# A change to a kernel

A Trainium2 kernel in raw Bass. Each change is traced through the code before it is run; then its result is given, and at the end why.

## The inputs

From the reference program:

~~~python
D_MODEL = 1024
BATCH = 1
SEQ = 512
DEPTH = 1
N_MEM = 256
XATTN_HEADS = 4
XATTN_HEAD_DIM = D_MODEL // XATTN_HEADS
D_FF = 2816
GLA_HEADS = 4
GLA_DK = 64
GLA_DV = 128
GLA_KEY_W = GLA_HEADS * GLA_DK
GLA_VAL_W = GLA_HEADS * GLA_DV
GATE_RANK = 16
GATE_TAU = 16.0
CHUNK = 64
CONV_W = 512
CONV_K = 3
D_MIX = GLA_VAL_W + CONV_W
EPS = 1e-6
IN_SPLITS = (GLA_KEY_W, GLA_KEY_W, GLA_VAL_W, GLA_VAL_W, GATE_RANK, GATE_RANK,
             CONV_W, CONV_W, CONV_W)
D_IN = sum(IN_SPLITS)
DEPTH_2 = 2
N_MIXERS = 2
N_META = 16
N_HEADS = 16
QK_NOPE_DIM = 64
QK_ROPE_DIM = 32
QK_HEAD_DIM = QK_NOPE_DIM + QK_ROPE_DIM
V_HEAD_DIM = 64
Q_LORA_RANK = 384
KV_LORA_RANK = 256
ROPE_THETA = 10000.0
Q_BLOCK = 128
POOL_WINDOWS = (2, 4, 8, 16)
N_POOL_GROUPS = len(POOL_WINDOWS)
POOL_GROUP_DIM = D_MODEL // N_POOL_GROUPS
CONV_WIDTH = 3
NORM_EPS = 1e-6
N_MLA_LAYERS = len(range(0, DEPTH_2, N_MIXERS))
N_POOL_LAYERS = DEPTH_2 - N_MLA_LAYERS
_drawn_inputs = setup_inputs
def setup_inputs(seed=0):
    out = dict(first_inputs(seed))
    for name, value in second_inputs(seed + 1).items():
        if name != "x":
            out[name + "_2"] = value
    return out
def setup_inputs(seed=0):
    import zlib
    import numpy as np
    out = dict(_drawn_inputs(seed))
    spreads = {}
    factors = {'ffn1_norm': 3.031,
     'gla_norm': 5.481,
     'conv_b': 3.444,
     'xattn_norm': 8.0,
     'mem_norm': 7.861,
     'ffn2_norm': 5.431,
     'ffn_conv_b_2': 5.291}
    for name, (base, spread) in spreads.items():
        noise = np.random.default_rng([zlib.crc32(name.encode()), seed]).standard_normal(out[name].shape)
        drawn = base * np.exp(spread * noise) if base else spread * noise
        out[name] = __import__('jax').numpy.asarray(drawn.astype(out[name].dtype))
    for name, factor in factors.items():
        out[name] = (out[name] * factor).astype(out[name].dtype)
    return out
~~~

## The kernel

This version passes the check below. Parts that the changes do not touch are left out, as marked.

~~~python
from contextlib import ExitStack
import numpy as np
import concourse.bass as bass
from concourse import mybir
F32 = mybir.dt.float32
F32R = mybir.dt.float32r
U32 = mybir.dt.uint32
ALU = mybir.AluOpType
ACT = mybir.ActivationFunctionType
AX = mybir.AxisListType
P = 128
D = 1024
KD = D // P
S1 = 512
META = 16
# ... lines 16 to 21 left out
FT = F // P
PARTS = ((0, 8), (8, 8), (16, 6))
EPS = 1e-6
# ... lines 25 to 36 left out
C_ID, C_ONE, C_MF, C_MB, C_NEG, C_NEGM, C_DUP, C_ROPE, C_COR, C_RST = 0, 128, 256, 384, 512, 640, 656, 784, 1312, 1376
C_END = 1888
GROUP_ROWS = (
# ... lines 40 to 74 left out
class Signal:
    def __init__(self, sem):
        self.sem = sem
        self.order = {}
        self.done = 0
    def declare(self, *keys):
        for k in keys:
            assert k not in self.order, k
            self.order[k] = len(self.order) + 1
    def at(self, key):
        return self.order[key]
    def inc(self, ins, key):
        self.done += 1
        assert self.order[key] == self.done, (key, self.done)
        ins.then_inc(self.sem, 1)
    def wait(self, eng, key):
        eng.wait_ge(self.sem, self.order[key])
class Unit:
    def __init__(self, kt, cols, src, form=None):
        self.kt, self.cols, self.src, self.form = kt, cols, src, form
# ... lines 95 to 103 left out
def program(nc, ctx, A, out):
    def sb(name, shape, dt=F32, scope=ctx):
        return scope.enter_context(nc.sbuf_tensor(name, shape, dt))
    def sem(name):
        return ctx.enter_context(nc.semaphore(name))
    X = sb("X", [P, KD, S2])
# ... lines 110 to 115 left out
    cols = sb("cols", [P, len(GROUP_ROWS), P])
    acc = sb("acc", [P, S2])
    sq = sb("sq", [P, 2, S2])
    ms = sb("ms", [P, S2 + 8])
# ... lines 120 to 127 left out
    ident = const[:, C_ID:C_ID + P]
    ones = const[:, C_ONE:C_ONE + P]
# ... lines 130 to 139 left out
    x_in = sb("x_in", [P, S1 // P, D], scope=start)
# ... lines 141 to 183 left out
    mem_in = sb("mem_in", [P, 2, D], scope=xat)
# ... lines 185 to 194 left out
    xv = sb("xv", [P, 2, D], scope=xat)
# ... lines 196 to 239 left out
    out_tok = sb("out_tok", [P, S1 // P, D], scope=end)
    sb("h_place_end", [P, 16 * S2 - S1 // P * D], scope=end)
    diag = sb("diag", [P, KD, P], scope=end)
    end.close()
    PS = [ctx.enter_context(nc.psum_tensor(f"PS{i}", [P, 2, 512], F32)) for i in range(4)]
# ... lines 245 to 248 left out
    unit_read = sem("unit_read")
    x_hi = sem("x_hi")
    x_lo = sem("x_lo")
    sq_done = sem("sq_done")
    acc_done = sem("acc_done")
    norm_sum = sem("norm_sum")
    norm_ms = sem("norm_ms")
# ... lines 256 to 263 left out
    conv_tap = sem("conv_tap")
    conv_mid = sem("conv_mid")
    conv_done = sem("conv_done")
    post_scaled = sem("post_scaled")
    post_added = sem("post_added")
    const_in = sem("const_in")
# ... lines 270 to 276 stand in the diff
    dve_step = sem("dve_step")
# ... lines 278 to 283 stand in the diff
    act_mix = Signal(sem("act_mix"))
    dve_mix = Signal(sem("dve_mix"))
    pe_x = Signal(sem("pe_x"))
    act_x = Signal(sem("act_x"))
    dve_x = Signal(sem("dve_x"))
    pe_m = Signal(sem("pe_m"))
    job_summed = Signal(sem("job_summed"))
    job_read = Signal(sem("job_read"))
    act_m = Signal(sem("act_m"))
    dve_m = Signal(sem("dve_m"))
    pe_h = Signal(sem("pe_h"))
    act_h = Signal(sem("act_h"))
    dve_h = Signal(sem("dve_h"))
    act_end = Signal(sem("act_end"))
    dve_end = Signal(sem("dve_end"))
# ... lines 299 to 317 left out
    w_in, w_out = A["w_in"][0], A["w_out"][0]
# ... lines 319 to 328 left out
    w_kv, w_q, w_o = A["xattn_w_kv"][0], A["xattn_w_q"][0], A["xattn_w_o"][0]
    xat_units = [straight(tiled(w_kv, KD, P * i, P), KD) for i in range(KD)]
    for hf in range(2):
        xat_units += [straight(w_kv[2 * P * i:2 * P * (i + 1), D + 512 * hf:D + 512 * (hf + 1)]
# ... lines 333 to 335 left out
    w_dqkv, w_uq, w_ukv, w_mo = A["mla_w_dqkv_2"][0], A["mla_w_uq_2"][0], A["mla_w_ukv_2"][0], A["mla_w_o_2"][0]
# ... lines 337 to 345 left out
    w_pool = A["pool_w_group_2"][0]
    pool_units = [straight(w_pool[g].rearrange("(k p) m -> p k m", p=P), 2, 2 * P) for g in range(4)]
    w_cu, w_cd = A["ffn_w_up_2"], A["ffn_w_down_2"]
# ... lines 349 to 353 left out
    phase("ffn1", ffn_units(A["ffn1_w_gate"][0], A["ffn1_w_up"][0], A["ffn1_w_down"][0], 0))
    phase("mix", mix_units)
    phase("xat", xat_units)
    phase("ffn2", ffn_units(A["ffn2_w_gate"][0], A["ffn2_w_up"][0], A["ffn2_w_down"][0], 0))
# ... lines 358 to 380 left out
    def slot_free(act, n):
        if n == XAT_HELD:
            pe_x.wait(act, ("s", 7))
        elif O_OUT + 2 <= n < O_OUT + 5:
            act.wait_ge(unit_summed, O_OUT)
        elif O_OUT + 5 <= n < O_OUT + KD:
            pe_m.wait(act, ("s", MH - 1, 1))
        elif PHASE["cffn0"] <= n < PHASE["cffn0"] + 4:
# ... lines 389 to 414 left out
    def sp_unit(sp, n, it, u):
        if n >= RAW or not (isinstance(it, int) and it == 0):
            sp.wait_ge(lo_done, halves(n, it, 1 - RAW, 0))
        sp.dma_start(raw_view(n, u), u.src(it)).then_inc(raw_loaded[n % RAW], 16)
# ... lines 419 to 443 left out
    def act_hi(act, n, it, u):
# ... lines 445 to 448 left out
        elif n >= SPLIT or not (isinstance(it, int) and it == 0):
            act.wait_ge(unit_summed, later(n, it, 1 - SPLIT))
        for d, r, _ in hi_lo_pieces(n, it, u, 0):
            ins = nc.scalar.activation(d, r, ACT.Copy)
# ... lines 453 to 457 left out
    def hi_to(act, n):
        while hi_next[0] <= min(n, NUNITS - 1):
            act_hi(act, hi_next[0], 0, FLAT[hi_next[0]])
            hi_next[0] += 1
    def psv(pair, blk):
        return PS[pair][:, 0, :] if blk == 1 else PS[pair][:, :, 0:width(blk) // 2]
    def sv(ap, blk):
        return ap if blk == 1 else ap.rearrange("p (c w) -> p c w", c=2)
# ... lines 466 to 470 left out
    def xt(m, blk):
        return X[:, m, S2 - width(blk):S2]
# ... lines 473 to 480 left out
    def pe_unit(pe, n, it, u, ahi, alo, outs, ready=None, cols0=0, signal=True, wait=True, ks=None):
# ... lines 482 to 486 left out
        for k in ks or range(u.kt):
# ... lines 488 to 491 left out
            if ready:
                ready(k)
            c0 = k * u.cols + cols0
# ... lines 495 to 504 left out
    def outs_of(pair, blk):
        return [(PS[pair][:, c, 0:w], c0, w) for c, c0, w in chunks(blk)]
    def pe_norm(pe, s, pair, blk):
        pe.wait_ge(acc_done, KD * s + KD)
        for ps, c, w in outs_of(pair, blk):
            ins = nc.tensor.matmul(ps, ones, acc[:, c:c + w], start=True, stop=True)
        return ins
    def pe_square(pe, s, pair, blk, k):
        pe.wait_ge(sq_done, KD * s + k + 1)
        for ps, c, w in outs_of(pair, blk):
            ins = nc.tensor.matmul(ps, ones, sq[:, k % 2, c:c + w], start=(k == 0), stop=(k == KD - 1))
        ins.then_inc(acc_done, 1)
    def pe_first_unit(pe, n, s, d, blk, free):
        pair = (n + 3) % 4
        if free:
            pe.wait_ge(unit_read, free)
        def ready(k):
            if k:
                pe_square(pe, s, pair, blk, k - 1)
            pe.wait_ge(x_lo, KD * d + k + 1)
        pe_unit(pe, n, 0, FLAT[n], lambda k: hi(k, blk), lambda k: lo(k, blk), outs_of(n % 4, blk), ready)
        pe_square(pe, s, pair, blk, KD - 1)
    def step_link(eng, sm):
        n = [0]
        def link(ins):
            n[0] += 1
            ins.then_inc(sm, 1)
            eng.wait_ge(sm, n[0])
# ... lines 533 to 546 stand in the diff
            with act.Fori(1, count - 1) as it:
                body(it)
        if count > 1:
            body(count - 1)
    def run_loop(eng, count, body):
        body(0)
# ... lines 553 to 557 left out
    def first(it):
        return isinstance(it, int) and it == 0
    def act_split(act, d, m, j, blk, gain):
        nc.scalar.activation(hi_in(d, m, blk), xt(m, blk), ACT.Identity, scale=gain(m)).then_inc(x_hi, 1)
    def act_square(act, s, m, j, src, w):
        if not (static(m) and KD * s + m < 2):
            act.wait_ge(acc_done, m + (KD * s - 1))
        nc.scalar.activation(sq[:, j % 2, 0:w], src, ACT.Square).then_inc(sq_done, 1)
    def dve_split(dve, d, m, blk, gain):
        dve.wait_ge(x_hi, m + (KD * d + 1))
        nc.vector.scalar_tensor_tensor(lo_in(d, m, blk), xt(m, blk), gain(m), hi_in(d, m, blk).bitcast(F32), ALU.mult,
                                       ALU.subtract).then_inc(x_lo, 1)
    def dve_acc(dve, s, m, j, w):
        dve.wait_ge(sq_done, m + (KD * s + 1))
        if static(m) and m == 0:
            nc.vector.tensor_copy(acc[:, 0:w], sq[:, 0, 0:w]).then_inc(acc_done, 1)
        else:
            dve.wait_ge(acc_done, m + KD * s)
            nc.vector.tensor_tensor(acc[:, 0:w], acc[:, 0:w], sq[:, j % 2, 0:w], ALU.add).then_inc(acc_done, 1)
    def act_sqrt(act, s, w):
        act.wait_ge(norm_ms, s + 1)
        act_rsqrt(act, sd[:, 0:w], ms[:, 0:w]).then_inc(norm_sd, 1)
# ... lines 580 to 593 left out
    def dve_norm(dve, link, s, pair, blk, rc=0):
        w = width(blk)
        if s in PE_SUMMED:
            dve.wait_ge(acc_done, KD * (s + 1))
        else:
# ... lines 599 to 605 stand in the diff
    def gain_of(name, index):
        return lambda m: column(name, index, m)
    G_FFN1, G_MIX, G_XAT = gain_of("ffn1_norm", 0), gain_of("mix_norm", 0), gain_of("xattn_norm", 0)
    G_MEM, G_FFN2, G_FIN = gain_of("mem_norm", 0), gain_of("ffn2_norm", 0), gain_of("final_norm", None)
    G_PRE = [gain_of("norm_mix_pre_2", i) for i in range(2)]
    G_POST = [gain_of("norm_mix_post_2", i) for i in range(2)]
# ... lines 612 to 614 left out
    def row_loads():
        loads = []
        for g, group in enumerate(GROUP_ROWS):
            at = 0
            for name, index, n in group:
                v = A[name]
# ... lines 621 to 625 left out
    ROW_LOADS = row_loads()
    ACT_ROWS = 10
    def act_start(act):
        act_log_exp(act)
        act.dma_start(*ROW_LOADS[0]).then_inc(gain_in, 16)
# ... lines 631 to 659 stand in the diff
        for g, n in enumerate(GROUP_SIZES):
            ins = nc.tensor.transpose(PS[g // 4][:, 1, (g % 4) * P:(g % 4) * P + n], rows[0:n, g, :], ident[0:n, 0:n])
        turned.inc(ins, "cols")
    def dve_rows(dve, link):
        turned.wait(dve, "cols")
        for g, n in enumerate(GROUP_SIZES):
            n0 = 0 if g else KD
            ins = nc.vector.tensor_copy(cols[:, g, n0:n], PS[g // 4][:, 1, (g % 4) * P + n0:(g % 4) * P + n])
        ins.then_inc(cols_ready, 1)
        dve.wait_ge(cols_ready, 2)
        pre = column("norm_mix_pre_2", 0, 0, KD)
        x_meta = X[:, :, 0:META]
        link(nc.vector.tensor_tensor(meta_t[:, :, :], x_meta, x_meta, ALU.mult))
        link(nc.vector.tensor_reduce(meta_sq[:, :], meta_t[:, :, :].rearrange("p k t -> p t k"), AX.X, ALU.add))
        nc.vector.tensor_tensor(meta_t[:, :, :], x_meta, pre.to_broadcast([P, KD, META]), ALU.mult).then_inc(cols_ready, 1)
        nc.vector.tensor_tensor(fin_g[:, :], column("final_norm", None, 0, KD), pre, ALU.mult).then_inc(cols_ready, 1)
    def dve_start(dve):
# ... lines 677 to 693 stand in the diff
                    pe_skewed(pe, n)
                    return
                for j in range(4):
                    begin = first(it) and pi == 0
                    if begin and j == 0 and s in PE_SUMMED:
                        pe_first_unit(pe, n, s, d, blk, n)
                        continue
# ... lines 701 to 713 stand in the diff
            run_loop(pe, nt // 2, up)
            n += 2 * nt
            def down(it, n=n, f0=f0, nt=nt):
                steps = [(j, 0, nt) for j in range(4)]
                if first(it) and blk > 1:
                    steps[0:2] = [(0, 0, nt - 1), (1, 0, EARLY), (0, nt - 1, nt), (1, EARLY, nt)]
                for j, k0, k1 in steps:
                    ready = None
                    if first(it) and j == 0:
                        ready = lambda k: pe.wait_ge(hid_lo, inv * FT + f0 + k + 1)
                    pe_unit(pe, n + j, it, FLAT[n + j], lambda k: h_hi[:, k, 0:width(blk)],
                            lambda k: h_lo[:, k, 0:width(blk)], outs_of((n + j) % 4, blk), ready,
# ... lines 726 to 728 left out
    def act_ffn(act, name, blk, inv, s, after):
# ... lines 730 to 732 left out
        for pi, (f0, nt) in enumerate(PARTS):
# ... lines 734 to 746 left out
                    act_hi(act, n + m, 0, FLAT[n + m])
            def up(it, n=n, pi=pi, f0=f0, count=count):
                for a in range(2):
                    g = (inv * FT + f0 + a) + 2 * it
                    soon = blk > 1 and first(it) and pi == 0 and a == 0 and s != S_CF0
# ... lines 752 to 758 stand in the diff
                    act.wait_ge(unit_read, later(n, it, 2 * a + 1))
                    if blk > 1:
                        f = (f0 + a) + 2 * it
                        nc.scalar.activation(g_conv[:, 0:w], g_buf[:, 2:2 + w], ACT.Identity, scale=tap(inv - 2, 2, f),
                                             bias=tap(inv - 2, 3, f)).then_inc(conv_tap, 1)
# ... lines 764 to 771 left out
                    elif not soon:
# ... lines 773 to 778 left out
                    nc.scalar.activation(h_hi[:, a + 2 * it, 0:w], hid[:, 0:w], ACT.Copy).then_inc(hid_hi, 1)
# ... lines 780 to 802 left out
    def dve_ffn(dve, link, name, blk, inv, s, after):
# ... lines 804 to 811 left out
        r = sv(rn[:, 0:w], blk)
        n_down = None
        for pi, (f0, nt) in enumerate(PARTS):
            def up(it, n=n, f0=f0):
                for a in range(2):
                    g = (inv * FT + f0 + a) + 2 * it
                    f = (f0 + a) + 2 * it
                    for b, (buf, cv_) in enumerate(((g_buf, g_conv), (u_buf, u_conv))):
# ... lines 820 to 822 left out
                        nc.vector.tensor_tensor(sv(dst, blk), psv(m % 4, blk), r, ALU.mult).then_inc(unit_read, 1)
# ... lines 824 to 842 left out
                if first(it) and n == 0:
# ... lines 844 to 846 left out
            def down(it, n=n, pi=pi, n_down=n_down):
                for j in range(4):
                    m = j + 4 * it
                    dve.wait_ge(unit_summed, later(n, it, j + 1))
                    ps = psv((n + j) % 4, blk)
                    if pi:
                        dve.wait_ge(unit_read, later(n_down, it, j + 1))
                    if blk == 1:
                        nc.vector.scalar_tensor_tensor(xt(m, 1), ps, 0.5, xt(m, 1), ALU.mult, ALU.add).then_inc(unit_read, 1)
                    elif pi == 0:
                        nc.vector.tensor_copy(sv(M[:, m, 0:w], blk), ps).then_inc(unit_read, 1)
                    else:
                        nc.vector.tensor_tensor(sv(M[:, m, 0:w], blk), ps, sv(M[:, m, 0:w], blk), ALU.add).then_inc(unit_read, 1)
# ... lines 860 to 864 left out
    def pe_post(pe, s, n):
        pe.wait_ge(unit_read, n)
        pe_norm(pe, s, n % 4, 2).then_inc(norm_sum, 1)
    def dve_post(dve, link, i, s, n, gain, d_next=None, g_next=None, blk_next=2):
# ... lines 869 to 888 left out
    def pe_out(pe, s, n):
# ... lines 890 to 899 left out
        pe.wait_ge(acc_done, KD * s + KD)
# ... lines 901 to 907 left out
        for t in OUT_ORDER:
            if t:
                dve_end.wait(pe, ("x_out", t))
            else:
                dve_end.wait(pe, "ms")
# ... lines 913 to 923 left out
    def act_out(act):
        turned.wait(act, ("x_out", 0))
        act_end.inc(nc.scalar.activation(by_half(out_tok[:, 0, :]), PS[pair_of(0)][:, :, :], ACT.Copy), ("x_out", 0))
        dve_end.wait(act, "ms")
        act_end.inc(act_rsqrt(act, sd[:, 0:S1 // P], ms[:, 0:S1 // P]), "root")
    def dve_out(dve, link):
        nt = S1 // P
        for t in (1, 2, 3):
            turned.wait(dve, ("x_out", t))
            dve_end.inc(nc.vector.tensor_copy(by_half(out_tok[:, t, :]), PS[pair_of(t)][:, :, :]), ("x_out", t))
            if t == 1:
                turned.wait(dve, "sums")
                dve_end.inc(nc.vector.tensor_scalar(ms[:, 0:nt], PS[0][:, 0, 0:nt], 1.0 / D, EPS, ALU.mult, ALU.add), "ms")
# ... lines 937 to 939 left out
        for t in OUT_ORDER:
            turned.wait(dve, ("m_out", t))
# ... lines 942 to 960 left out
    def pe_mixer(pe):
        n = PHASE["mix"]
        H, L = (lambda k: hi(k, 1)), (lambda k: lo(k, 1))
        def unit(j, ready=None):
# ... lines 965 to 969 left out
        for t in range(4):
            ins = nc.tensor.matmul(PS[pr_][:, 1, t:t + 1], acc[:, t * P:(t + 1) * P], ones[:, 0:1], start=True, stop=True)
        ins.then_inc(norm_sum, 1)
        unit(1)
        unit(2)
        pe.wait_ge(norm_ms, S_MIX + 1)
# ... lines 976 to 1001 left out
        for i in range(4):
            for t in range(4):
                ins = nc.tensor.transpose(SIDE[i][:, t * P:(t + 1) * P], t3[:, i, t * P:(t + 1) * P], ident)
            pe_mix.inc(ins, ("kt", i))
        for j in range(4):
# ... lines 1007 to 1010 left out
            elif j >= 2:
# ... lines 1012 to 1050 left out
        def output_norm(h):
            act_mix.wait(pe, ("osq", h))
            dve_mix.wait(pe, ("att", 2 if h < 2 else 3))
            pe_mix.inc(nc.tensor.matmul(SIDE[h], ones, osq[h], start=True, stop=True), ("osum", h))
# ... lines 1055 to 1070 left out
        dve_mix.wait(pe, ("oread", 1))
        pe.wait_ge(unit_read, m - 2)
        pe.wait_ge(lo_done, 2 * (m + 2))
        for at in range(KD):
            pe.wait_ge(x_lo, KD * D_MIXO + at + 1)
            for j in range(2):
# ... lines 1077 to 1083 stand in the diff
            if j < 4:
                dve_mix.wait(pe, ("oread", j))
            for k in memory_tiles(j):
                pe_memory(pe, k)
            if j == KD - 1:
                pe_memory_sum(pe)
# ... lines 1090 to 1095 left out
    def pe_memory(pe, k):
# ... lines 1097 to 1099 left out
        for t in range(2):
            ins = nc.tensor.transpose(SIDE[k % 4][:, t * P:(t + 1) * P], mem_in[:, t, k * P:(k + 1) * P], ident)
        pe_x.inc(ins, ("mt", k))
    def pe_memory_sum(pe):
        dve_x.wait(pe, ("macc", KD - 1))
        nc.tensor.matmul(SIDE[3][:, 0:MEM], ones, m_acc[:, :], start=True, stop=True)
        for t in range(2):
            ins = nc.tensor.matmul(SIDE[3][:, MEM + t:MEM + t + 1], m_acc[:, t * P:(t + 1) * P], ones[:, 0:1],
# ... lines 1108 to 1119 left out
    def dve_memory(dve, link, m):
# ... lines 1121 to 1129 left out
        if m == KD - 2:
            pe_x.wait(dve, "msum")
            dve_x.inc(nc.vector.tensor_scalar(m_ms[:, :], SIDE[3][:, 0:MEM + 2], 1.0 / D, EPS, ALU.mult, ALU.add), "mms")
# ... lines 1133 to 1145 left out
    OMS = [ms[:, 0:S1], ms[:, 0:S1], att[:, 0, 0, :], att[:, 1, 0, :]]
    OSD = [sd[:, 0:S1], sd[:, 0:S1], att[:, 0, 1, :], att[:, 1, 1, :]]
    def act_mixer(act):
        n = PHASE["mix"]
        hi_to(act, n + 2)
        dve_mix.wait(act, "gz")
        act.dma_start(gate_w[0:16, 0:256], A["gate_fwd_w"][0]).then_inc(small_in, 16)
        act.dma_start(gate_w[16:32, 256:512], A["gate_bwd_w"][0]).then_inc(small_in, 16)
        act_sqrt(act, S_MIX, S1 + 4)
        hi_to(act, n + 4)
# ... lines 1156 to 1167 left out
        hi_to(act, n + 6)
        dve_mix.wait(act, "scan")
        act_mix.inc(nc.scalar.activation(t3[:, :, :], t1[:, :, :], ACT.Exp, scale=1.0 / 16), "eq")
        hi_to(act, n + 7)
# ... lines 1172 to 1176 left out
        hi_to(act, n + 10)
        for j in range(4):
            hi_to(act, n + 9 + j + 2)
# ... lines 1180 to 1182 left out
        for i in range(4):
            pe_mix.wait(act, ("kt", i))
            act_mix.inc(nc.scalar.activation(kst_tok[:, i, :, :], SIDE[i].rearrange("p (t f) -> p t f", t=4), ACT.Copy),
                        ("ktc", i))
        hi_to(act, n + 18)
        for j in range(4):
            hi_to(act, n + 17 + j + 2)
# ... lines 1190 to 1192 left out
        hi_to(act, n + 23)
# ... lines 1194 to 1199 left out
        def split(h):
            dve_mix.wait(act, ("y", h))
            nc.scalar.activation(hi(h, 1), o_gla[:, h % 2, :], ACT.Copy).then_inc(x_hi, 1)
        hi_to(act, n + 24)
        square(0)
        square(1)
        hi_to(act, n + 25)
# ... lines 1207 to 1209 left out
        hi_to(act, n + 26)
        act.wait_ge(unit_summed, n + W_OUT)
        for j in range(4):
            dve_mix.wait(act, ("c", j))
            nc.scalar.activation(hi(4 + j, 1), cv[:, j, :], ACT.Copy).then_inc(x_hi, 1)
        root(2)
# ... lines 1216 to 1222 stand in the diff
        act_out_units(act, n + W_OUT, S_XAT, beside=lambda m: act_memory(act, m))
    def act_out_units(act, n, s, d=None, gain=None, beside=None):
        for m in range(KD):
            hi_to(act, n + m + 2)
            act.wait_ge(unit_read, n + m + 1)
            if d is not None:
                act_split(act, d, m, m, 1, gain)
            act_square(act, s, m, m, xt(m, 1), S1)
            if beside:
                beside(m)
    def dve_out_units(dve, n, s, d=None, gain=None, beside=None):
        for m in range(KD):
            dve.wait_ge(unit_summed, n + m + 1)
            nc.vector.tensor_tensor(xt(m, 1), PS[(n + m) % 4][:, 0, :], xt(m, 1), ALU.add).then_inc(unit_read, 1)
            if d is not None:
                dve_split(dve, d, m, 1, gain)
            dve_acc(dve, s, m, m, S1)
# ... lines 1240 to 1415 left out
    def pe_xat(pe):
# ... lines 1417 to 1447 left out
        def turn(i):
            dve_x.wait(pe, ("pn", i))
            if i:
                act_x.wait(pe, ("tc", i - 1))
            for mt in range(2):
                ins = nc.tensor.transpose(XT[:, mt * P:(mt + 1) * P], xp[:, i % 3, mt * P:(mt + 1) * P], ident)
            pe_x.inc(ins, ("t", i))
# ... lines 1455 to 1463 left out
        def beside(x):
            if x == 0:
                pe.wait_ge(norm_ms, S_XAT + 1)
# ... lines 1467 to 1471 left out
        def query(j):
            def ready(k):
# ... lines 1474 to 1479 left out
            pe_unit(pe, n + j, 0, FLAT[n + j], H, L, [(XQ[j], 0, S1)], ready, wait=False)
            if j == 0:
                pe.wait_ge(unit_read, n)
                pe_norm(pe, S_XAT, (n + 3) % 4, 1).then_inc(norm_sum, 1)
# ... lines 1484 to 1488 left out
        def out_part(j, ks):
            def ready(k):
# ... lines 1491 to 1493 left out
            pe_unit(pe, n_o + j, 0, FLAT[n_o + j], lambda k: o_hi[:, k, :], lambda k: o_lo[:, k, :], outs_of((n_o + j) % 4, 1),
                    ready, signal=ks[-1] == KD - 1, wait=False, ks=ks)
# ... lines 1496 to 1518 left out
    def act_xat(act):
# ... lines 1520 to 1541 left out
        def upper(h):
            for dt in range(2):
                pe_x.wait(act, ("pv", h, dt))
                nc.scalar.activation(o_hi[:, 2 * h + dt, :], XV[dt], ACT.Copy).then_inc(x_hi, 1)
# ... lines 1546 to 1606 left out
    def act_fin_split(act, m, j):
        if static(m) and m == 0:
            act.wait_ge(cols_ready, 4)
            nc.scalar.activation(XHI[:, :, 0:META], meta_t[:, :, :], ACT.Copy).then_inc(meta_hi, 1)
        nc.scalar.activation(XHI[:, m, META:S2], xt(m, 1), ACT.Identity, scale=fin_gain(m)).then_inc(x_hi, 1)
# ... lines 1612 to 1621 left out
    def act_fin(act):
        for k in range(KD):
            if k == KD // 2:
                hi_to(act, PHASE["mla"] + 2)
            act.wait_ge(acc_done, KD * S_MLA + k - 1)
            nc.scalar.activation(sq[:, k % 2, 0:S1], xt(k, 1), ACT.Square, scale=G_FIN(k)).then_inc(sq_done, 1)
        hi_to(act, PHASE["mla"] + 3)
        act.wait_ge(norm_ms, S_MLA + 1)
        act_rsqrt(act, sd[:, 0:S2], ms[:, 0:S2]).then_inc(norm_sd, 2)
    def dve_fin(dve, link):
        dve.wait_ge(norm_sum, len([x for x in range(S_FIN + 1) if x not in PE_SUMMED]))
        fin_sum = PS[(PHASE["mla"] + 2) % 4][:, 0, :]
        nc.vector.tensor_scalar(fin_ms, fin_sum, 1.0 / D, EPS, ALU.mult, ALU.add).then_inc(norm_ms, 1)
        link(nc.vector.memset(ms[:, 0:META], EPS))
        nc.vector.tensor_copy(acc[:, 0:META], meta_sq[:, :])
        dve.wait_ge(norm_ms, S_FIN + 1)
        link(nc.vector.tensor_scalar(ms[:, META:S2], fin_ms, EPS, None, ALU.mult))
        for k in range(KD):
            dve.wait_ge(sq_done, KD * S_MLA + k + 1)
            to = acc[:, META:S2]
            if k == 0:
                nc.vector.tensor_copy(to, sq[:, 0, 0:S1]).then_inc(acc_done, 1)
            else:
                dve.wait_ge(acc_done, KD * S_MLA + k)
                nc.vector.tensor_tensor(to, to, sq[:, k % 2, 0:S1], ALU.add).then_inc(acc_done, 1)
        dve.wait_ge(norm_sum, len([x for x in range(S_MLA + 1) if x not in PE_SUMMED]))
        nc.vector.scalar_tensor_tensor(two(ms[:, 0:S2]), psv((PHASE["mla"] + 3) % 4, 2), 1.0 / D, two(ms[:, 0:S2]), ALU.mult,
                                       ALU.add).then_inc(norm_ms, 1)
# ... lines 1650 to 1691 left out
    JOBS = FIRST_JOBS + PRE_JOBS + [job for x in range(len(SEQ)) for job in JOB_AT[x]]
# ... lines 1693 to 1700 left out
    def job_bank(job):
        pair, c = bank_at(JOBS.index(job))
# ... lines 1703 to 1782 left out
    def pe_mla(pe):
        n = PHASE["mla"]
        for j in range(6):
            if j == 0:
                pe.wait_ge(meta_lo, 1)
            if j == 2:
                pe.wait_ge(norm_ms, S_FIN + 1)
            if j == 3:
                pe.wait_ge(norm_ms, S_MLA + 1)
            def ready(k, j=j):
                if j == 0:
                    pe.wait_ge(x_lo, KD * D_MLA + k + 1)
                if j == 2 and k == 5:
                    pe_norm(pe, S_MLA, (n + 3) % 4, 2).then_inc(norm_sum, 1)
# ... lines 1797 to 1803 left out
            if j == 0:
                pe.wait_ge(unit_read, n)
                pe_norm(pe, S_FIN, (n + 2) % 4, 1).then_inc(norm_sum, 1)
# ... lines 1807 to 1865 left out
    def pe_out_half(pe, n, j, c, ready=None):
        return pe_unit(pe, n + j, 0, FLAT[n + j], lambda k: hi(k, 2), lambda k: lo(k, 2), outs_of(out_pair(j), 2)[c:c + 1],
                       ready, signal=False, wait=False)
    SUM_PAIR = 2
    def pe_skewed(pe, n):
        def half(j, c, ready):
            return pe_unit(pe, n + j, 0, FLAT[n + j], lambda k: hi(k, 2), lambda k: lo(k, 2),
                           outs_of((n + j) % 4, 2)[c:c + 1], ready, signal=c == 1, wait=False)
        def sums():
            pe.wait_ge(acc_done, KD * (S_MLAP + 1))
            nc.tensor.matmul(PS[SUM_PAIR][:, 1, 0:CW], ones, acc[:, CW:S2], start=True, stop=True).then_inc(norm_sum, 1)
# ... lines 1877 to 1891 left out
        def sum_b(k):
            if k == 4:
                pe.wait_ge(acc_done, KD * (S_CF0 + 1))
                nc.tensor.matmul(PS[SUM_PAIR][:, 1, 0:CW], ones, acc[:, CW:S2], start=True, stop=True).then_inc(norm_sum, 1)
        half(2, 1, sum_b)
        pe.wait_ge(norm_ms, S_CF0 + 1)
# ... lines 1898 to 2071 left out
    def act_mla_out(act, n):
        gain = G_POST[0]
        act.wait_ge(unit_summed, n + 1)
        act.wait_ge(acc_done, KD * S_MLAP)
        act_h.inc(nc.scalar.activation(sq[:, 0, A_HALF], PS[out_pair(0)][:, 0, 0:CW], ACT.Square), ("qa", 0))
        nc.scalar.activation(sq[:, 0, B_HALF], PS[out_pair(0)][:, 1, 0:CW], ACT.Square).then_inc(sq_done, 1)
        nc.scalar.activation(two(M[:, 0, :]), psv(out_pair(0), 2), ACT.Identity, scale=gain(0)).then_inc(unit_read, 1)
# ... lines 2079 to 2086 left out
        def out_b(j):
            act.wait_ge(unit_summed, n + j + 1)
            act.wait_ge(acc_done, KD * S_MLAP + j - 1)
            src = PS[out_pair(j)][:, 1, 0:CW]
            nc.scalar.activation(sq[:, j % 2, B_HALF], src, ACT.Square).then_inc(sq_done, 1)
            nc.scalar.activation(M[:, j, B_HALF], src, ACT.Identity, scale=gain(j)).then_inc(unit_read, 1)
# ... lines 2093 to 2115 left out
        act.wait_ge(norm_ms, S_MLAP + 1)
        act_rsqrt(act, sd[:, B_HALF], ms[:, B_HALF]).then_inc(norm_sd, 1)
        dve_h.wait(act, "msha")
        act_h.inc(act_rsqrt(act, sd[:, A_HALF], ms[:, A_HALF]), "sdha")
        for k in range(KD):
            act.wait_ge(post_added, k + 1)
            nc.scalar.activation(XHI[:, k, B_HALF], X[:, k, B_HALF], ACT.Identity, scale=G_FPRE[0](k)).then_inc(x_hi, 1)
            nc.scalar.activation(SQ_B[k], X[:, k, B_HALF], ACT.Square).then_inc(sq_done, 1)
        act.wait_ge(norm_ms, S_CF0 + 1)
        act_rsqrt(act, sd[:, B_HALF], ms[:, B_HALF]).then_inc(norm_sd, 1)
    def dve_mla(dve, link):
        n = PHASE["mla"]
        R = rn[:, 0:S2]
        for t in range(5):
# ... lines 2130 to 2132 left out
            nc.vector.tensor_tensor(two(cq[:, t % 3, :]), psv((n + t) % 4, 2), two(R), ALU.mult).then_inc(unit_read, 1)
# ... lines 2134 to 2149 left out
        nc.vector.tensor_tensor(two(q4[:, 0, :]), psv((n + 5) % 4, 2), two(R), ALU.mult).then_inc(unit_read, 1)
# ... lines 2151 to 2203 left out
    def dve_mla_out(dve, link):
        def acc_b(s, m, src):
            dve.wait_ge(sq_done, KD * s + m + 1)
            if m == 0:
                nc.vector.tensor_copy(acc[:, B_HALF], src).then_inc(acc_done, 1)
            else:
                dve.wait_ge(acc_done, KD * s + m)
                nc.vector.tensor_tensor(acc[:, B_HALF], acc[:, B_HALF], src, ALU.add).then_inc(acc_done, 1)
# ... lines 2212 to 2248 left out
        dve.wait_ge(norm_sum, len([x for x in range(S_MLAP + 1) if x not in PE_SUMMED]))
        mean(B_HALF, 1).then_inc(norm_ms, 1)
# ... lines 2251 to 2271 left out
        dve.wait_ge(norm_sum, len([x for x in range(S_CF0 + 1) if x not in PE_SUMMED]))
        mean(B_HALF, 1).then_inc(norm_ms, 1)
        dve.wait_ge(norm_sd, S_CF0 + 1)
        root(B_HALF)
    def dve_job(dve, n, job):
# ... lines 2277 to 2282 left out
        elif job.kind == "k":
# ... lines 2284 to 2298 left out
    pool_mixed = Signal(sem("pool_mixed"))
    pool_evac = Signal(sem("pool_evac"))
    pool_mixed.declare(*range(KD))
    pool_evac.declare(*range(0, KD, 2))
# ... lines 2303 to 2308 left out
    def pe_pool(pe):
        n = PHASE["pool"]
        pe.wait_ge(unit_read, n)
        for k in range(KD):
            pe_square(pe, S_POOL, SUMS, 2, k)
# ... lines 2314 to 2328 left out
        pe.wait_ge(norm_ms, S_POOL + 1)
        for m in range(KD):
            pe_square(pe, S_POOLP, SUMS, 2, m)
    def act_pool(act):
        n = PHASE["pool"]
        def evacuate(g):
            act.wait_ge(unit_summed, n + g + 1)
            for m in (2 * g, 2 * g + 1):
                ins = nc.scalar.activation(two(grouped[:, m, :]), psv(m % 3, 2), ACT.Identity,
# ... lines 2338 to 2342 left out
        act_sqrt(act, S_POOL, S2)
        for g in range(4):
            hi_to(act, n + g + 2)
            evacuate(g)
        for m in range(KD):
            pool_mixed.wait(act, m)
            act_square(act, S_POOLP, m, m, M[:, m, :], S2)
    def window_sums(add, a, dst, win):
        src, span, turn = a, 1, 0
        while span < win:
            to, lo_ = dst[turn], 2 * span - 1
            add(to[:, :, lo_:], src[:, :, lo_:], src[:, :, lo_ - span:S2 + 16 - span])
            src, span, turn = to, 2 * span, 1 - turn
# ... lines 2356 to 2361 left out
    def dve_pool(dve, link):
# ... lines 2363 to 2365 left out
        dve.wait_ge(acc_done, KD * (S_POOL + 1))
        nc.vector.tensor_scalar(two(ms[:, 0:S2]), psv(SUMS, 2), 1.0 / D, EPS, ALU.mult, ALU.add).then_inc(norm_ms, 1)
        for k in range(3, KD):
            dve_split(dve, D_POOL, k, 2, G_PRE[1])
        dve.wait_ge(norm_sd, S_POOL + 1)
        newton(link, rn[:, 0:S2], ms[:, 0:S2], rt[:, 0:S2], sd[:, 0:S2])
        for g, win in enumerate(WINDOWS):
# ... lines 2373 to 2376 left out
            src = window_sums(lambda to, a, b: link(nc.vector.tensor_tensor(to, a, b, ALU.add)), pa[:, 2 * g:2 * g + 2, :],
# ... lines 2378 to 2382 left out
                pool_mixed.inc(nc.vector.scalar_tensor_tensor(M[:, k, :], src[:, i, 16:], 1.0 / win, pa[:, k, 16:], ALU.mult,
                                                              ALU.subtract), k)
        pool_mixed.wait(dve, KD - 1)
    @block.sync
    def _(sp):
# ... lines 2388 to 2394 stand in the diff
                for to, v in ROW_LOADS[ACT_ROWS:]:
                    sp.dma_start(to, v).then_inc(rows_in, 16)
                sp.dma_start(const[:, front:], A["const"][:, front:]).then_inc(rest_in, 16)
        for _ in walk(sp, step):
            pass
        for i, t in enumerate(OUT_ORDER):
            sp.wait_ge(out_ready, i + 1)
            sp.dma_start(out[0, t * P:(t + 1) * P, :], out_tok[:, t, :]).then_inc(out_done, 16)
        sp.wait_ge(out_done, 16 * (S1 // P))
# ... lines 2404 to 2412 left out
    def _(act):
        act_start(act)
        act_ffn(act, "ffn1", 1, 0, S_FFN1, lambda m, j: (act_split(act, D_MIX, m, j, 1, G_MIX),
                                                         act_square(act, S_MIX, m, j, xt(m, 1), S1)))
# ... lines 2417 to 2422 left out
        act_post(act, 1, S_CF0P, S_POOL, D_POOL, G_PRE[1])
        act_pool(act)
        act_post(act, 2, S_POOLP, S_CF1, D_CF1, G_FPRE[1], 3)
        act_ffn(act, "cffn1", 3, 3, S_CF1, lambda m, j: (act_square(act, S_CF1P, m, j, M[:, m, 0:S3], S3),
# ... lines 2427 to 2429 left out
    def _(pe):
        pe_start(pe)
        pe_ffn(pe, "ffn1", 1, 0, S_FFN1, D_FFN1)
# ... lines 2433 to 2439 left out
        pe_ffn(pe, "cffn1", 3, 3, S_CF1, D_CF1)
        pe_out(pe, S_CF1P, PHASE["cffn1"] + 68)
    @block.vector
    def _(dve):
        link = step_link(dve, dve_step)
        dve_start(dve)
        dve_ffn(dve, link, "ffn1", 1, 0, S_FFN1, lambda m, j: (dve_split(dve, D_MIX, m, 1, G_MIX),
                                                               dve_acc(dve, S_MIX, m, j, S1)))
# ... lines 2448 to 2452 left out
        dve_ffn(dve, link, "cffn0", 2, 2, S_CF0, lambda m, j: dve_acc(dve, S_CF0P, m, j, S2))
        dve_post(dve, link, 1, S_CF0P, PHASE["cffn0"] + 68, G_FPOST[0])
        dve_pool(dve, link)
        dve_post(dve, link, 2, S_POOLP, 3, G_POST[1], D_CF1, G_FPRE[1], 3)
        dve_ffn(dve, link, "cffn1", 3, 3, S_CF1, lambda m, j: dve_acc(dve, S_CF1P, m, j, S3))
        dve_out(dve, link)
INPUTS = ("x", "mem", "ffn1_norm", "ffn1_w_gate", "ffn1_w_up", "ffn1_w_down", "mix_norm", "w_in", "gate_fwd_w", "gate_fwd_b",
# ... lines 2460 to 2464 left out
def kernel(**inputs):
# ... lines 2466 to 2473 left out
    out = nc.dram_tensor("out_0", (1, S1, D), F32, kind="ExternalOutput").ap()
# ... lines 2475 to 2477 left out
~~~

## The check

Each version is built for the chip and then run in the instruction-level simulator with its race detector on. The run must end, and the outputs must be finite and agree with the reference within bounds. A version can fail by a data race, a semaphore race, a deadlock, NaN or inf, wrong values, a read of memory that it has not written, or a refusal by the build. The simulator fills memory that was never written with NaN and refuses most reads of bytes that still belong to an earlier tile.

## Change 1, to the kernel above

~~~diff
--- before.py
+++ after.py
@@ -270,7 +270,8 @@
     rows_in = sem("rows_in")
     gain_in = sem("gain_in")
     rest_in = sem("rest_in")
-    x_loaded = sem("x_loaded")
+    x_loaded = [sem(f"x_loaded{t}") for t in range(S1 // P)]
+    mem_loaded = sem("mem_loaded")
     meta_loaded = sem("meta_loaded")
     small_in = sem("small_in")
     out_done = sem("out_done")
@@ -278,6 +279,7 @@
     act_step = sem("act_step")
     mla_zero = sem("mla_zero")
     x_ready = Signal(sem("x_ready"))
+    x_ready_act = Signal(sem("x_ready_act"))
     cols_ready = sem("cols_ready")
     turned = Signal(sem("turned"))
     pe_mix = Signal(sem("pe_mix"))
@@ -533,14 +535,15 @@
         return link
     block = ctx.enter_context(nc.Block())
     S_FFN1, S_MIX, S_XAT, S_FFN2, S_FIN, S_MLA, S_MLAP, S_CF0, S_CF0P, S_POOL, S_POOLP, S_CF1, S_CF1P = range(13)
-    PE_SUMMED = (S_FFN1, S_POOL, S_POOLP, S_CF1)
+    PE_SUMMED = (S_POOL, S_POOLP, S_CF1)
     D_FFN1, D_MIX, D_MIXO, D_XAT, D_XATO, D_FFN2, D_MLA, D_CF0, D_POOL, D_CF1 = range(10)
     OUT_ORDER = (1, 2, 3, 0)
-    turned.declare("gain", "meta", *[("x", k) for k in range(KD)], "cols",
+    turned.declare("gain", ("x", 0), ("x", 1), "meta", ("x", 2), ("x", 3, 0), ("x", 3, 1), "cols",
                    ("x_out", 0), ("x_out", 1), ("x_out", 2), "sums", ("x_out", 3), *[("m_out", t) for t in OUT_ORDER])
     act_end.declare(*[("diag", m) for m in range(KD)], ("x_out", 0), "root")
     dve_end.declare(("x_out", 1), "ms", ("x_out", 2), ("x_out", 3))
-    x_ready.declare("meta", *[("x", k) for k in range(KD)])
+    x_ready.declare(("x", 0), "meta", ("x", 2), ("x", 3))
+    x_ready_act.declare(("x", 1), ("x", 3))
     def act_loop(act, count, body):
         body(0)
         if count > 2:
@@ -599,7 +602,8 @@
             dve.wait_ge(norm_sum, len([x for x in range(s + 1) if x not in PE_SUMMED]))
         if rc:
             link(nc.vector.tensor_scalar(ms[:, w:w + rc], PS[pair][:, 1, 0:rc], 1.0 / D, EPS, ALU.mult, ALU.add))
-        nc.vector.tensor_scalar(sv(ms[:, 0:w], blk), psv(pair, blk), 1.0 / D, EPS, ALU.mult, ALU.add).then_inc(norm_ms, 1)
+        total = PS[3][:, 1, :] if s == S_FFN1 else psv(pair, blk)
+        nc.vector.tensor_scalar(sv(ms[:, 0:w], blk), total, 1.0 / D, EPS, ALU.mult, ALU.add).then_inc(norm_ms, 1)
         dve.wait_ge(norm_sd, s + 1)
         w += rc
         newton(link, rn[:, 0:w], ms[:, 0:w], rt[:, 0:w], sd[:, 0:w])
@@ -631,29 +635,54 @@
         act.dma_start(meta_in[:, :], A["meta_tokens_2"]).then_inc(meta_loaded, 16)
         for to, v in ROW_LOADS[1:ACT_ROWS]:
             act.dma_start(to, v).then_inc(rows_in, 16)
-        hi_to(act, 1)
+        turned.wait(act, ("x", 1))
+        x_ready_act.inc(nc.scalar.activation(x_tile(1), x_bank(1), ACT.Copy), ("x", 1))
+        turned.wait(act, ("x", 3, 1))
+        x_ready_act.inc(nc.scalar.activation(x_tile(3)[:, KD // 2:], x_bank(3)[:, KD // 2:], ACT.Copy), ("x", 3))
+        hi_to(act, 0)
         act.wait_ge(cols_ready, 1)
+        x_ready.wait(act, ("x", 3))
         for k in range(KD):
-            x_ready.wait(act, ("x", k))
+            if k == 2:
+                hi_to(act, 1)
+            elif k == KD // 2:
+                x_ready_act.wait(act, ("x", 3))
             act_split(act, D_FFN1, k, k, 1, G_FFN1)
+        for k in range(KD):
+            if k == 2:
+                hi_to(act, 2)
             act_square(act, S_FFN1, k, k, xt(k, 1), S1)
+    def x_tile(t):
+        return X[:, :, META + t * P:META + (t + 1) * P]
+    def x_bank(t):
+        return PS[(t + 2) % 4][:, :, :].rearrange("p c (k t) -> p (c k) t", t=P)
     def pe_start(pe):
+        def turn(t, c):
+            for k in range(c * KD // 2, (c + 1) * KD // 2):
+                ins = nc.tensor.transpose(x_bank(t)[:, k, :], x_in[:, t, k * P:(k + 1) * P], ident)
+            return ins
         pe.wait_ge(const_in, 16)
         pe.wait_ge(gain_in, 16)
         turned.inc(nc.tensor.transpose(PS[0][:, 1, 0:KD], rows[0:KD, 0, :], ident[0:KD, 0:KD]), "gain")
+        for t in range(2):
+            pe.wait_ge(x_loaded[t], 16)
+            turn(t, 0)
+            turned.inc(turn(t, 1), ("x", t))
         pe.wait_ge(meta_loaded, 16)
         for k in range(KD):
             ins = nc.tensor.transpose(PS[1][:, 1, k * META:(k + 1) * META], meta_in[:, k * P:(k + 1) * P],
                                       ident[0:META, 0:META])
         turned.inc(ins, "meta")
-        pe.wait_ge(x_loaded, 16 * (S1 // P))
-        for k in range(KD):
-            if k >= 4:
-                x_ready.wait(pe, ("x", k - 4))
-            for t in range(S1 // P):
-                ins = nc.tensor.transpose(PS[(k + 2) % 4][:, 0, t * P:(t + 1) * P], x_in[:, t, k * P:(k + 1) * P], ident)
-            turned.inc(ins, ("x", k))
-        x_ready.wait(pe, ("x", KD - 1))
+        pe.wait_ge(x_loaded[2], 16)
+        pe.wait_ge(cols_ready, 1)
+        turn(2, 0)
+        turned.inc(turn(2, 1), ("x", 2))
+        pe.wait_ge(x_loaded[3], 16)
+        x_ready.wait(pe, "meta")
+        turned.inc(turn(3, 0), ("x", 3, 0))
+        turned.inc(turn(3, 1), ("x", 3, 1))
+        x_ready.wait(pe, ("x", 3))
+        x_ready_act.wait(pe, ("x", 3))
     def pe_rows(pe):
         pe.wait_ge(rest_in, 16)
         pe.wait_ge(rows_in, 16 * (len(ROW_LOADS) - 1))
@@ -677,17 +706,26 @@
         turned.wait(dve, "gain")
         nc.vector.tensor_copy(cols[:, 0, 0:KD], PS[0][:, 1, 0:KD]).then_inc(cols_ready, 1)
         dve.wait_ge(cols_ready, 1)
+        turned.wait(dve, ("x", 0))
+        x_ready.inc(nc.vector.tensor_copy(x_tile(0), x_bank(0)), ("x", 0))
         turned.wait(dve, "meta")
         x_ready.inc(nc.vector.tensor_copy(X[:, :, 0:META], PS[1][:, 1, 0:KD * META].rearrange("p (k t) -> p k t", k=KD)),
                     "meta")
-        for k in range(KD):
-            turned.wait(dve, ("x", k))
-            x_ready.inc(nc.vector.tensor_copy(xt(k, 1), PS[(k + 2) % 4][:, 0, :]), ("x", k))
+        turned.wait(dve, ("x", 2))
+        x_ready.inc(nc.vector.tensor_copy(x_tile(2), x_bank(2)), ("x", 2))
+        turned.wait(dve, ("x", 3, 0))
+        x_ready.inc(nc.vector.tensor_copy(x_tile(3)[:, 0:KD // 2], x_bank(3)[:, 0:KD // 2]), ("x", 3))
         for k in range(KD):
             dve_split(dve, D_FFN1, k, 1, G_FFN1)
+        for k in range(KD):
+            dve_acc(dve, S_FFN1, k, k, S1)
     EARLY = 3
     def pe_ffn(pe, name, blk, inv, s, d):
         n = PHASE[name]
+        def start_sum(k):
+            if k == 4:
+                pe.wait_ge(acc_done, KD * (S_FFN1 + 1))
+                nc.tensor.matmul(PS[3][:, 1, :], ones, acc[:, 0:S1], start=True, stop=True).then_inc(norm_sum, 1)
         for pi, (f0, nt) in enumerate(PARTS):
             def up(it, n=n, pi=pi):
                 if first(it) and pi == 0 and s == S_CF0:
@@ -701,13 +739,14 @@
                     ready = None
                     if begin and j == 0:
                         ready = lambda k: pe.wait_ge(x_lo, KD * d + k + 1)
-                    if begin and j == 3:
+                    if begin and j == 3 and n:
                         pe.wait_ge(norm_ms, s + 1)
+                    if begin and j == 2 and not n:
+                        ready = start_sum
                     pe_unit(pe, n + j, it, FLAT[n + j], lambda k: hi_in(d, k, blk), lambda k: lo_in(d, k, blk),
                             outs_of((n + j) % 4, blk), ready)
-                    if begin and j == 0:
-                        if n:
-                            pe.wait_ge(unit_read, n)
+                    if begin and j == 0 and n:
+                        pe.wait_ge(unit_read, n)
                         pe_norm(pe, s, (n + 3) % 4, blk).then_inc(norm_sum, 1)
                 if first(it) and pi == 0 and n == 0:
                     pe_rows(pe)
@@ -752,7 +791,7 @@
                     skewed = pi == 0 and s == S_CF0
                     if skewed:
                         ahead(n, 2 * it + a, 0)
-                    else:
+                    elif n or a or not first(it):
                         look(it, n, 2 * a, count)
                     if first(it) and pi == 0 and a == 0 and not skewed:
                         act_sqrt(act, s, w)
@@ -1077,7 +1116,7 @@
                 pe_out_tile(pe, m + j, H, L, 1, at)
             if at == 0:
                 output_norm(3)
-        pe.wait_ge(x_loaded, 16 * (S1 // P + 1))
+        pe.wait_ge(mem_loaded, 16)
         dve_mix.wait(pe, ("oms", 3))
         for j in range(2, KD):
             m = n + W_OUT + j
@@ -1216,7 +1255,7 @@
         split(0)
         split(1)
         square(3)
-        act.dma_start(mem_in[:, :, :], A["mem"][0].rearrange("(t p) d -> p t d", p=P)).then_inc(x_loaded, 16)
+        act.dma_start(mem_in[:, :, :], A["mem"][0].rearrange("(t p) d -> p t d", p=P)).then_inc(mem_loaded, 16)
         split(2)
         root(3)
         split(3)
@@ -2388,7 +2427,7 @@
         front = C_ONE + P
         sp.dma_start(const[:, 0:front], A["const"][:, 0:front]).then_inc(const_in, 16)
         for t in range(S1 // P):
-            sp.dma_start(x_in[:, t, :], A["x"][0, t * P:(t + 1) * P, :]).then_inc(x_loaded, 16)
+            sp.dma_start(x_in[:, t, :], A["x"][0, t * P:(t + 1) * P, :]).then_inc(x_loaded[t], 16)
         def step(sp, n, it, u):
             sp_unit(sp, n, it, u)
             if static(it) and n == RAW - 1:
~~~

### Trace

1. Hunks in order.
- `x_loaded` becomes four semaphores; `mem_loaded` and `x_ready_act` are added.
- `S_FFN1` leaves `PE_SUMMED`; the `turned`, `x_ready` and `x_ready_act` orders are redeclared.
- `dve_norm` reads `PS[3][:, 1, :]` for `S_FFN1`.
- `act_start` copies x tile 1 and half of tile 3, then splits, then squares. `pe_start` transposes by token tile into whole pairs. `dve_start` copies tiles 0, 2 and half of 3, splits, then runs `dve_acc`.
- `pe_ffn` gains `start_sum`, used at unit 2; the `norm_ms` wait and `pe_norm` are limited to n nonzero.
- `act_ffn` skips the first `look` for n = 0.
- Mem load and wait use `mem_loaded`; SP loads use `x_loaded[t]`.

2. Semaphores for loads. Each `x_loaded[t]` gets one +16 from SP and one wait of 16 on PE. `mem_loaded` gets one +16 and one wait of 16. The old shared total 16·5 disappears with its wait. Any further use of `x_loaded` as a single semaphore would sit in unprinted lines; the printed ones are all converted.

3. Signal order. PE increments `turned`: gain 1, x0 2, x1 3, meta 4, x2 5, (x,3,0) 6, (x,3,1) 7, cols 8 in `pe_rows`. This equals the declaration, so the asserts hold. DVE increments `x_ready`: x0 1, meta 2, x2 3, x3 4, as declared. ACT increments `x_ready_act`: x1 1, x3 2. Each semaphore has one incrementing engine, and each engine's increments come in program order.

4. Banks. `x_bank(t)` is `PS[(t+2)%4]`, all 1024 columns: t0 in PS2, t1 in PS3, t2 in PS0, t3 in PS1. `p c (k t)` to `p (c k) t` gives 2·4 groups of 128; c and k merge because the c step is 512 = 4·128. `turn(t, c)` covers k = 4c to 4c+3, one bank each. Gain occupies PS0 half 1, columns 0 to 7; meta occupies PS1 half 1, columns 0 to 127.

5. Does tile 2 overwrite gain too early? PE waits `cols_ready` 1, incremented by the DVE copy of gain from PS0. Closed by `pe.wait_ge(cols_ready, 1)`. Does tile 3 overwrite meta? `x_ready.wait(pe, "meta")` waits for 2, which the meta copy raises. Closed.

6. Bank collisions in tile 3. After `turn(3, 0)` fills PS1 half 0, DVE reads half 0 while PE writes half 1 and ACT then reads `x_bank(3)[:, 4:]`, half 1. These are different banks. DVE reads PS2 while PE writes PS3, then PE writes PS1 meta while ACT reads PS3 and DVE PS2. Tile 2 writes PS0 only. No pair shares a bank.

7. Deadlock in the start. DVE: gain, x0, meta, x2, x3 half. PE needs `cols_ready` before x2 and meta before x3; both come from DVE steps that need only earlier PE transposes. ACT waits for turned 3, then 7, before `cols_ready` 1. PE's final waits are `x_ready` 4 and `x_ready_act` 2, each raised after turned 6 or 7. No cycle. `hi_to(act, 0)` now follows the ACT copies; unit 0 feeds only `pe_ffn`, so nothing in PE's start waits on it. SP's raw loads for n below RAW wait on nothing printed.

8. Who covers every split's read of X? ACT split k reads four tiles: `x_ready.wait(act, ("x", 3))` covers tiles 0, 2 and DVE's half of tile 3. Its own tile 1 and upper half of 3 need completion: the in-order queue does not give this. For k below 4 only tile 1 is at stake, and no explicit wait on `x_ready_act` precedes k = 0. PE's turned 7 gives nothing about tile 1. Does `x_ready` 4 imply it? DVE's tile 3 needs PE's turn(3,0), which depends on `x_loaded[3]` and meta, not on `x_ready_act`. So the explicit chain leaves ACT tile 1 copy to ACT split 0 ordered only by the ACT queue, with several ACT instructions between (the tile 3 copy, and unit 0's pieces in `hi_to(act, 0)`). The Trainium skill's VectorE page says a same-engine read after write is not safe by drain with consecutive instructions, one intervening op removing it; the ScalarE case is named too. Here the intervening copy increments and later ACT waits exist, but none waits on this copy.

9. Is this how the detector would see it? The k = 4 wait, `x_ready_act.wait(act, ("x", 3))`, shows the author treats same-engine reads as needing a wait: it orders the tile 3 half, whose channels k = 4 to 7 are first read there. For tile 1, k = 0 to 3 are read before that wait. Printed kernel code has same-engine links for adjacent steps, such as `link(...)` on DVE and `dve.wait_ge(acc_done, m + KD * s)`. Yet one printed counterexample exists: `dve_fin` writes `acc[:, 0:META]` with no link, and only PE reads it later.

10. Could some other wait on ACT cover tile 1? Between it and split 0 ACT waits `turned` 7, then `hi_to(act, 0)`'s waits, `cols_ready` 1, and `x_ready` 4. `hi_to(act, 0)` waits on raw loading in left-out lines, not on ACT's copy. `turned` 7 from PE: before `turn(3,1)` PE has waited for `x_loaded`, `cols_ready` and `x_ready` meta, all DVE or DMA. None depends on `x_ready_act` 1. DVE never waits on ACT before then. So no semaphore carries tile 1's completion to split 0.

11. Does DVE's split read tile 1 safely? `dve.wait_ge(x_hi, m + 1)` follows ACT's split m, which was issued after the tile 1 copy on a strict FIFO engine whose completion is in order; its semaphore comes after. DVE's own tile 2 and 3 copies: ACT split 0 waited `x_ready` 4 and DVE waited `x_hi`, so the ordering is transitive. Only ACT's own read remains.

12. Squares and accumulation. `act_square` for k ≥ 2 waits `acc_done` k − 1; `dve_acc` raises it per k, reaching 8. sq buffers alternate, and square k waits for accumulation k − 2. All `x_hi` are raised before squares; DVE finishes splits first, so no cycle. `hi_to(act, 1)` at k = 2 of splitting precedes PE's need; `hi_to(act, 2)` sits after square 1. Unit 2's slot may wait `unit_summed` or raw loads; units 0 and 1 need splits only, which precede it.

13. `start_sum` at unit 2, k = 4: waits `acc_done` 8, then writes PS3 half 1, while unit 2 accumulates in PS2. PS3 was read by ACT (tile 1), covered by PE's `x_ready_act` 2. Unit 3 writes PS3 half 0 for blk 1. `dve_norm` reads half 1: a different bank. `pe_rows` writes half 1 of `PS[g // 4]` after `up(0)`; groups below 12 leave PS3 alone, but the group count is left out. `norm_sum` count: S_FFN1 now counts as 1, and later counts recompute from `PE_SUMMED`, all shifting by one. The `acc_done` base KD·(s+1) is unchanged, since DVE raises 8 where PE did.

14. `act_ffn` first `look` skipped for n = 0, a = 0: unit 2's high part was already done, and unit 3 follows by a later `look`, whose body is left out; `hi_to` is monotone. `act_sqrt` waits `norm_ms` 1, from DVE after `norm_sum` 1, which needs unit 2's high part: done. PE unit 3 needs high part 3, issued after sqrt; no cycle. The norm_ms wait omitted at j = 3 protected the old sum bank, now separate.

15. Operands: ACT and DVE read PSUM fp32 with 3-D patterns; each operand stays within its partitions. GpSimd is not involved.

16. Weighing. Everything across engines closes. The remaining place is ACT's tile 1 copy read by ACT splits 0 to 3 with no wait on `("x", 1)`; the author's wait for `("x", 3)` at k = 4 comes late for it. A detector that demands a semaphore for same-engine read after write would report it there first. Against this, the copy is separated by another ACT copy and unit 0's pieces, and in-order completion may count: `act.wait_ge(acc_done...)`-style waits elsewhere do not settle it. However, `x_ready_act.wait(act, ("x", 3))` would be needless if in-order completion counted. The forecast is a data race on X between ACT's tile 1 copy and split 0.

Verdict before the run: it fails with a data race (chance of passing: 36 in 100).

### Result

The version failed with a data race.

~~~text
RaceCondition: Single-core race (core 0)
READ(X) without proper synchronization with prior op WRITE(X) which is Activation instruction #12, but this READ is only synchronized with Activation instructions through #0.
Prior Instruction I-2750 : ACT Activation wait:S[turned]>=3 out=[dt.float32@X_set+144:[[4224, 128], [528, 8], [1, 128]]] in=[dt.float32@PS3_set:[[1024, 128], [1, 1024]], 0, 1, 0] func=ActivationFunctionType.Copy  update:S[x_ready_act]++1
Current Instruction I-2758 : ACT Activation wait:S[x_ready]>=4 out=[dt.float32r@XHI_set:[[4224, 128], [1, 512]]] in=[dt.float32@X_set+16:[[4224, 128], [1, 512]], 0, dt.float32@cols_set:[[768, 128], [1, 1]], 0] func=ActivationFunctionType.Identity  update:S[x_hi]++1
~~~

## Trying a fix

Steps 8 and 10 found it: instruction I-2750 is the tile 1 copy, `S[x_ready_act]++1`, and I-2758 is split 0, which waits only for `S[x_ready]>=4`. A repair must wait for `("x", 1)` on ACT; placed before the tile 3 copy, it also precedes the second increment.

~~~diff
--- before.py
+++ after.py
@@ -638,4 +638,5 @@
         turned.wait(act, ("x", 1))
         x_ready_act.inc(nc.scalar.activation(x_tile(1), x_bank(1), ACT.Copy), ("x", 1))
+        x_ready_act.wait(act, ("x", 1))
         turned.wait(act, ("x", 3, 1))
         x_ready_act.inc(nc.scalar.activation(x_tile(3)[:, KD // 2:], x_bank(3)[:, KD // 2:], ACT.Copy), ("x", 3))
~~~

Every split follows the new wait for `x_ready_act` 1, and splits 4 to 7 keep the wait for 2. `x_hi` carries this ordering to the DVE splits. The wait needs only the copy issued before it, so it adds no cycle. The remaining risk is a hidden fault: the body of `look`, which likely prepares unit 3, or reuse of `x_in` bytes in left-out lines. The printed counts of `norm_sum` and `acc_done` agree, so passing is likely. Chance of passing: 86 in 100.

The patched version passed the check.

The pass confirms that the added wait for `("x", 1)` on ACT closes the race, with no second fault behind it; the patched version was not run on a chip. This is a cure. It gives up a small overlap: the tile 3 copy and unit 0's pieces can no longer start before the tile 1 copy completes. The repair did not have to be the wait for `("x", 1)`: `x_ready_act.wait(act, ("x", 3))` moved in front of split 0 would also cover the tile 1 copy, because its count of 2 takes in both increments. The forecast guessed at the left-out body of `look`. No other printed place needs the same repair.

## Why change 1 failed

A later read on the same engine needs a wait or an explicit drain that covers the write; queue order alone does not supply it. The message applies that rule, and the Trainium skill's VectorE page agrees. Before the change DVE copied every column of X, and `x_ready.wait(act, ("x", k))` covered each split. Chip harm is unclear: that page measured stale reads between consecutive ops and says one intervening DVE op removes them, while here the tile 3 copy intervenes on ACT.

The trace in hindsight. Steps 8 and 10 decided it. Step 9's doubt, whether ACT's queue order might suffice, is settled for the checker by the message. Its `dve_fin` line is no counterexample: `dve_fin` does not read `acc[:, 0:META]` back on DVE, so no same-engine read of it goes without a wait there.

Step 11 holds. The message counts synchronisation "through" an instruction number, and in `dve_rows` only the last copy into `cols` raises `cols_ready`, so a later compute instruction's semaphore covers earlier compute instructions on its engine. DVE's wait on `x_hi` therefore covers the earlier tile 1 copy. ACT's own split 0 had no such wait in front of it.

The group count in step 13 and `look` in step 14 rested on left-out lines. The message gives the first: a partition of `cols` holds 768 elements, which is six groups of 128, so `pe_rows` leaves PS3 alone. The body of `look` stays unprinted; the patched version leaves it as it was, and it passed.

To carry over. When copies are moved onto the engine that later reads them, list each slice it writes and find a wait that covers the copy before the first read that touches the slice, not only before a later one. The copy's own count will do, and so will the count of a later compute instruction on the same engine or a chain of waits through another engine that starts from such a count.
